# A change to a kernel

A Trainium2 kernel in raw Bass. Each change is traced through the code before it is run; then its result is given, and at the end why.

## The inputs

From the reference program:

~~~python
D_MODEL = 1024
BATCH = 1
SEQ = 512
DEPTH = 2
N_MEM = 256
HEAD_DIM = 64
MIX_WIDTH = 3 * D_MODEL // 4
MIX_HEADS = MIX_WIDTH // HEAD_DIM
MEM_HEADS = 4
MEM_WIDTH = MEM_HEADS * HEAD_DIM
NSA_KV_GROUPS = 4
NSA_GROUP_SIZE = MIX_HEADS // NSA_KV_GROUPS
KV_WIDTH = NSA_KV_GROUPS * HEAD_DIM
CMP_BLOCK = 32
CMP_STRIDE = 16
CMP_HIDDEN = 2 * HEAD_DIM
SEL_BLOCK = 64
SEL_TOPN = 16
WINDOW = 512
NSA_Q_BLOCK = 64
FORCE_SCORE = 1.0e4
NSA_IN = MIX_WIDTH + 6 * KV_WIDTH + 3 * MIX_HEADS + MEM_WIDTH
DECAY_LORA = 64
ICLR_LORA = 64
GATE_LORA = 160
RW_SHIFT = 3 * MIX_WIDTH + DECAY_LORA + ICLR_LORA + GATE_LORA
RW_IN = RW_SHIFT + MEM_WIDTH
GN_EPS = 64e-5
FFN_HIDDEN = -(-8 * D_MODEL // (3 * 256)) * 256
N_NSA = (DEPTH + 1) // 2
N_RWKV = DEPTH // 2
RMS_EPS = 1e-6
NEG_INF = -1e30
DEPTH_2 = 1
MEM_LEN = 256
D_MIX = D_MODEL
SSD_DIM = D_MIX // 2
SSD_HEAD_DIM = 64
SSD_HEADS = SSD_DIM // SSD_HEAD_DIM
SSD_GROUPS = 2
SSD_STATE = 64
CONV_K = 4
CHUNK = 128
SB_HEAD_DIM = 64
def setup_inputs(seed=0):
    out = dict(first_inputs(seed))
    for name, value in second_inputs(seed + 1).items():
        if name != "x":
            out[name + "_2"] = value
    return out
def setup_inputs(seed=0):
    import zlib
    import numpy as np
    out = dict(_drawn_inputs(seed))
    spreads = {}
    factors = {'norm_mem': 7.57,
     'rw_w2': 8.0,
     'rw_k_k': 2.924,
     'rw_lnx_b': 5.107,
     'norm_mix_g_2': 2.809,
     'conv_b_2': 4.397,
     'ssd_norm_g_2': 6.049,
     'sb_norm_g_2': 5.12,
     'norm_xa_g_2': 8.0,
     'norm_mem_g_2': 8.0,
     'norm_ff_g_2': 10.319,
     'final_g_2': 8.081}
    for name, (base, spread) in spreads.items():
        noise = np.random.default_rng([zlib.crc32(name.encode()), seed]).standard_normal(out[name].shape)
        drawn = base * np.exp(spread * noise) if base else spread * noise
        out[name] = __import__('jax').numpy.asarray(drawn.astype(out[name].dtype))
    for name, factor in factors.items():
        out[name] = (out[name] * factor).astype(out[name].dtype)
    return out
~~~

## The kernel

This version passes the check below. Parts that the changes do not touch are left out, as marked.

~~~python
import math
from contextlib import ExitStack
import numpy as np
import concourse.bass as bass
from concourse import mybir
F32 = mybir.dt.float32
F16 = mybir.dt.float16
BF16 = mybir.dt.bfloat16
ALU = mybir.AluOpType
ACT = mybir.ActivationFunctionType
AX = mybir.AxisListType
P = 128
D = 1024
KC = D // P
S = 512
TT = S // P
M = 256
# ... lines 18 to 40 left out
FFT = FF // P
EPS1, EPS2, EPS_GN = 1e-6, 1e-5, 64e-5
NSLOT = 3
# ... lines 44 to 53 left out
NBANK = 4
# ... lines 55 to 65 left out
        self.sem, self.names = sem, names
    def at(self, name, rnd):
        return rnd * len(self.names) + self.names.index(name) + 1
class Tile:
    def __init__(self, n, eng, order):
        self.n, self.bank, self.eng, self.order = n, n % NBANK, eng, order
        self.split = None
def block_stack(nc, a, out, upto=None):
    ctx = ExitStack()
    with ctx:
# ... lines 76 to 120 left out
        bank = [banks[:, i, :] for i in range(8)]
# ... lines 122 to 131 left out
        acc_full = sem("acc_full")
# ... lines 133 to 167 left out
        d_root = sem("d_root")
# ... lines 169 to 259 left out
        tiles, order = [], {"v": 0, "a": 0}
        def tile(eng):
            t = Tile(len(tiles), eng, order[eng])
            order[eng] += 1
            tiles.append(t)
# ... lines 265 to 271 left out
        def panel(*srcs):
            p = {"slot": len(panels) % NSLOT, "n": len(panels), "until": None}
            before = panels[-NSLOT]["level"] if len(panels) >= NSLOT else 0
            p["parts"] = [(f(wring[:, p["slot"], :]), src) for f, src in srcs]
            p["level"] = before + 16 * len(srcs)
# ... lines 277 to 287 left out
        def summed_panel(w_dram, pr, k0, kk):
            q = kk * P
            rows_of = lambda hf: slice((hf * FP + k0) * P, (hf * FP + k0 + kk) * P)
            cols_of = lambda n: slice((2 * pr + n) * P, (2 * pr + n) * P + P)
# ... lines 292 to 297 left out
            views = lambda u, cut: tuple(cut(four(t)) for t in (raw, w_hi[:, u["at"], :], w_lo[:, u["at"], :]))
            p["plain"], p["summed"] = plain_u, sum_u
            p["steps"] = []
            for u, cut, opens, sums in ((plain_u, lambda v: v[:, 0:3, :], True, None),
                                        (sum_u, lambda v: v[:, 0:4:3, :], True, "first"),
                                        (sum_u, lambda v: v[:, 1:3, :], False, "second")):
                st = dict(n=p["n"], slot=p["slot"], level=p["level"], m=len(splits), unit=u, opens=opens, sums=sums,
                          flat=views(u, cut), nsum=3 * nsummed[0], raw=four(raw))
# ... lines 306 to 314 left out
        def until_tile(p, t):
            if "m" in p:
                p["unit"]["read"] = (acc_full, t.n + 1)
                t.split = p["m"]
            else:
                p["until"] = (acc_full, t.n + 1)
# ... lines 321 to 332 left out
        for nm in ("norm1", "norm_mem", "norm2"):
            vrow(nm, a[nm].rearrange("l (k p) -> (l k) p", p=P), 2 * KC)
        for nm in ("final_norm", "final_g_2"):
            vrow(nm, a[nm].rearrange("(k p) -> k p", p=P), KC)
        for nm in ("norm_mix_g_2", "norm_xa_g_2", "norm_mem_g_2", "norm_ff_g_2"):
            vrow(nm, a[nm].rearrange("l (k p) -> (l k) p", p=P), KC)
        for nm in ("ssd_norm_g_2", "sb_norm_g_2"):
            vrow(nm, a[nm].rearrange("l (k p) -> (l k) p", p=P), 4)
        vrow("rw_mu", a["rw_mu"][:, 0:20 * P].rearrange("l (k p) -> (l k) p", p=P), 20)
        for nm in ("rw_w0", "rw_a0", "rw_k_k", "rw_k_a", "rw_lnx_w", "rw_lnx_b"):
            vrow(nm, a[nm].rearrange("l (k p) -> (l k) p", p=P), 6)
# ... lines 344 to 414 left out
        for gp in range(2):
            for r in range(3):
# ... lines 417 to 421 left out
                if len(nsa_jobs) == NBANK:
# ... lines 423 to 441 left out
        cmp_hid = [tile("v") for _ in range(2)]
# ... lines 443 to 447 left out
        for l in range(2):
# ... lines 449 to 451 left out
            jobs = []
            for c in range(2):
                t, mm, v = feature_tile(w, c * P, P, mn[l], "v", n=M)
                jobs.append((t, mm, kmT[l][:, c, :], v, None))
            w = columns(a["w_mem_kv"][l], M, M)
            t, mm, v = token_tile(w, 0, M, mn[l], range(2), "v")
            jobs.append((t, mm, vm[l][:, :, :], v, range(2)))
            mem_jobs.append(jobs)
        cmp_res = [tile("v") for _ in range(2)]
# ... lines 461 to 506 left out
        sides = [slice(0, HD), slice(HD, P)]
# ... lines 508 to 541 left out
        def residual(w_dram, h, k):
            jobs = []
            per_panel = PANEL // k
            for c0 in range(0, D, per_panel):
                w = columns(w_dram, c0, per_panel, k)
                for c in range(per_panel // P):
                    t, mm, v = feature_tile(w, c * P, P, h, "v", k=k)
                    jobs.append((t, mm, (c0 // P) + c, v))
            return jobs
        def residual_half(w_dram, h, k, hf):
            ts = [tile("v") for _ in range(4)]
# ... lines 553 to 557 left out
            return hf, ts, ps, h
# ... lines 559 to 561 left out
        for b in range(4):
            cs = slice(b * M, b * M + M)
# ... lines 564 to 581 left out
        def swiglu(l):
            nm = deferred(xT, hF, ("norm2", l * KC), [acc_a], rows=rsb[:, :])
            jobs = []
            wi = a["w_ffn_in"][l]
            for e_, b in enumerate(PAIRED):
# ... lines 587 to 589 left out
                jobs.append((feature_tile(w, 0, P, hF, "v"), feature_tile(w, P, P, hF, "v"), e_))
            return [nm, jobs, [], l]
        def out_pair(w_dram, pr):
            ts = [tile("v") for _ in range(2)]
            ps = [(summed_panel(w_dram, pr, k0, min(4, FP - k0)), k0, min(4, FP - k0)) for k0 in range(0, FP, 4)]
            b_ = [4, 6, 7, 5] if pr % 2 else [(ts[0].n + i) % NBANK for i in range(4)]
            return dict(n=pr, ts=ts, ps=ps, banks=[b_[0], b_[3], b_[1], b_[2]])
        ffn = [swiglu(0)]
        ffn[0][2] = [out_pair(a["w_ffn_out"][0], pr) for pr in range(4)]
        rT, kT7, vT7 = blk(0, 6), blk(6, 6), blk(12, 6)
        kkT, bT, bonT = blk(18, 6), blk(24, 6), blk(30, 6)
        lo, lo2, lo3, qm1 = blk(36)[:, 0, :], blk(37)[:, 0, :], blk(38)[:, 0, :], blk(39, 2)
        n1b = deferred(xT, hT, ("norm1", KC), [acc_a], rows=rsb[:, :])
        ffn[0].append(n1b)
        tzr = ntmp
        wr = a["rw_w_in"][0]
        rw_jobs = []
        def rw_panel(b):
            return columns(wr, b * M, M)
        def shift_job(w, c, j, m=P):
# ... lines 610 to 618 stand in the diff
                rp_tiles[i - LORA0].update(w=tile("a"), a=tile("a"), g=tile("a"))
            for j in range(JP):
                if RP0[j] + 1 == i:
                    rp_tiles[j]["n"] = tile("a")
            for j in range(JP):
                if BON0[j] == i:
                    rp_tiles[j]["b"] = tile("v")
        w = rw_panel(9)
        for c in range(2):
            shift_job(w, c, 18 + c)
        w = columns(wr, 2560, 32)
        shift_job(w, 0, 20, 32)
        w = columns(wr, 2592, M)
# ... lines 632 to 638 stand in the diff
                shift_job(w, c, 2 * b + c)
                rw_tiles(len(rw_jobs) - 1)
        rw_tiles(len(rw_jobs))
        shift_n = {j: n for n, j in enumerate(x[4] for x in rw_jobs if x[4] is not None)}
        lw = blk(14, 3)[:, :, :].rearrange("p a w -> p (a w)")
        lw2 = blk(10, 2)[0:32, :, :].rearrange("p a w -> p (a w)")[:, 0:MIX]
        lora_dmas = [(lw[0:64, 0:MIX], a["rw_w2"][0]), (lw[64:128, 0:MIX], a["rw_a2"][0]),
                     (lw[:, MIX:2 * MIX], a["rw_g2"][0, 0:P, :]), (lw2, a["rw_g2"][0, P:160, :])]
        att_stage["mem1"] = [len(groups)]
        mem_groups(1, qm1, (18, 20, 22, 30), (24, 26, 28), [bank[7], bank[7]])
        att_stage["mem1"].append(len(groups))
# ... lines 650 to 676 left out
        EARLY = NBANK
        wo_jobs[1], wo_early = [], []
        of_mix = lambda p_, k: mix[p_][:, k, :] if k < JP else hT[p_][:, k, :]
        for c0 in range(0, D, M):
            w = columns(a["w_o"][1], c0, M)
            for c in range(M // P):
# ... lines 683 to 685 left out
                prods = lambda ks: [(w[a_][:, k, c * P:c * P + P], of_mix(b_, k), w, k) for k in ks
                                    for a_, b_ in (("hi", 0), ("hi", 1), ("lo", 0))]
                if len(wo_early) < EARLY:
                    wo_early.append((t, v, prods((6, 7))))
                    wo_jobs[1].append((t, [(v, prods(range(JP)))], c0 // P + c, v))
                else:
                    wo_jobs[1].append((t, [(v, prods(range(KC)))], c0 // P + c, v))
        ffn.append(swiglu(1))
# ... lines 694 to 697 left out
        mem2_tiles = [tile("va"[k % 2]) for k in range(KC // 2)]
        until_tile(mem2_panel, mem2_tiles[-1])
        ffn[1][2] += [out_pair(a["w_ffn_out"][1], pr) for pr in range(2)]
        mem2_norm = deferred(memT2, mn2, ("norm_mem_g_2", 0), [blk(35)[:, 0, 0:M]], n=M, eps_col=1, rows=rsbm2, colr=rcol[:, 8:10])
        kxT, vx = blk(44, 4, M), blk(46, 2)
        mem2_jobs = []
        for b in range(2):
            w = columns(a["w_xk_2"][0], b * M, M)
            for c in range(2):
                t, mm, v = feature_tile(w, c * P, P, mn2, "v", n=M)
                mem2_jobs.append((t, mm, kxT[:, 2 * b + c, :], v, None))
        for b in range(2):
            w = columns(a["w_xv_2"][0], b * M, M)
            t, mm, v = token_tile(w, 0, M, mn2, range(2), "va"[b % 2])
            mem2_jobs.append((t, mm, vx[:, :, b * M:b * M + M], v, range(2)))
        ffn[1][2] += [out_pair(a["w_ffn_out"][1], pr) for pr in range(2, 4)]
        n1f = deferred(xT, hT, ("norm_mix_g_2", 0), [acc_a, acc_b], rows=r1row, colr=rcol[:, 0:TT], gains=("final_norm", 0))
        ffn[1].append(n1f)
# ... lines 716 to 718 left out
        z_jobs, conv_jobs, qkv_jobs = [], [], []
        for b in range(2):
            w = columns(wi2, b * M, M)
            for c in range(2):
                t, mm, v = feature_tile(w, c * P, P, hT, "v")
                z_jobs.append((t, mm, zT[:, 2 * b + c, :], v))
# ... lines 725 to 734 left out
        for c0, dst, sc in ((1288, q2, HD ** -0.5), (1800, k2, 1.0)):
            if dst is k2:
                xd_tiles = [tile("v") for _ in range(4)]
# ... lines 738 to 794 left out
        ff1_jobs = []
        for b in range(16):
            w = columns(a["w_ff1_2"][0], b * M, M)
            for c in range(2):
                t, mm, v = feature_tile(w, c * P, P, hF, "v")
                ff1_jobs.append((t, mm, 2 * b + c, v))
        ff2_halves = [residual_half(a["w_ff2_2"][0], hid, FFT, hf) for hf in range(2)]
        yT = blk(36, 8)
        n2f = deferred(xT, (yT,), ("final_g_2", 0), [acc_a], eps_col=1, colr=rcol[:, 0:TT])
        out_sb = blk(0, 4, D)
        out_tiles = [(tile("va"[i // TT]), i % TT, i // TT) for i in range(2 * TT)]
# ... lines 806 to 814 stand in the diff
                for w, k0, kk in pr["ps"]:
                    nread += 1
                    w["plain"]["read"] = (panel_read, nread)
                    if w is pr["ps"][-1][0]:
                        w["summed"]["read"] = (acc_full, pr["ts"][1].n + 1)
                    else:
                        nread += 1
                        w["summed"]["read"] = (panel_read, nread)
        for hf, ts, ps, h in ff2_halves:
            for w, k0, kk in ps:
                if w is ps[-1][0]:
                    until_tile(w, ts[-1])
# ... lines 827 to 829 left out
        def split_next(pairs, pr, i):
# ... lines 831 to 834 left out
            if pr["n"] < 3 and not (pairs is ffn[1][2] and pr["n"] == 1):
                return pairs[pr["n"] + 1]["ps"][0][0]["steps"][2]["m"]
            return splits_until(m + AHEAD, m)
        def read_out(eng, ts):
            for e, s_ in (("v", evac_v), ("a", evac_a)):
                n = [t.order for t in ts if t.eng == e]
                if n:
                    eng.wait_ge(s_, max(n) + 1)
# ... lines 843 to 864 left out
        jobs_of = lambda jobs: [j[0] for j in jobs]
        block = ctx.enter_context(nc.Block())
        @block.sync
        def _(sp):
# ... lines 869 to 878 left out
            for tt in range(TT):
                read_out(sp, [t for t, tt_, _ in out_tiles if tt_ == tt])
# ... lines 881 to 883 left out
        def _(pool):
# ... lines 885 to 922 left out
            for hf in range(2):
                s_ = slice(hf * HD, hf * HD + HD)
# ... lines 925 to 964 left out
            sums(ffn[0][0])
            sums(n1b)
# ... lines 967 to 989 left out
            sums(ffn[1][0])
            sums(mem2_norm)
            sums(n1f)
            read_out(pool, xd_tiles)
# ... lines 994 to 1002 left out
            for H in range(2 * TT):
                c, g = divmod(H, 2)
                gs, cs = slice(g * HD, g * HD + HD), slice(c * P, c * P + P)
# ... lines 1006 to 1027 left out
        def _(pe):
            mm = nc.tensor.matmul
            seen = set()
            def opened(t):
                if t.n >= NBANK and t not in own_bank:
                    read_out(pe, [tiles[t.n - NBANK]])
            def arrived(w):
                if w["n"] not in seen:
                    seen.add(w["n"])
                    if "m" in w:
                        pe.wait_ge(split_lo, w["m"] + 1)
                    else:
                        pe.wait_ge(landed[w["slot"]], w["level"])
            def products(t, sums, nm=None, between=None):
                opened(t)
                for x, (v, prods) in enumerate(sums):
                    if x and between is not None:
                        between()
                    for i, p in enumerate(prods):
                        if p[2] is not None:
                            arrived(p[2])
                        if nm is not None and (nm["j"], p[3]) not in seen:
                            seen.add((nm["j"], p[3]))
                            if p[3] < nm["k"]:
                                pe.wait_ge(nm["sem"], nm["c"] + p[3] + 1)
                        last = mm(v, p[0], p[1], start=(i == 0), stop=(i == len(prods) - 1))
                last.then_inc(acc_full, 1)
            def turned(t, views):
                opened(t)
                for v, src in views:
                    last = nc.tensor.transpose(v, src, ident[0:src.shape[0], 0:src.shape[0]])
                last.then_inc(acc_full, 1)
            def row_sums(dn):
                pe.wait_ge(d_sum, dn["a0"] + (dn["k"] - 1) * len(dn["accs"]))
                for i, acc in enumerate(dn["accs"]):
                    if dn["rows"] is not None:
                        last = mm(bank[(4, 6)[i]][:, 0:dn["n"]], ones[:], acc, start=True, stop=True)
                    if dn["colr"] is not None:
                        for tt in range(dn["n"] // P):
                            c = 8 * i + tt
                            last = mm(bank[5][:, c:c + 1], acc[:, tt * P:tt * P + P], ones[:, 0:1], start=True, stop=True)
                last.then_inc(d_part, 1)
            def gemm(jobs, nm=None, sums=None, at=0, then={}):
                for n, j in enumerate(jobs):
                    products(j[0], j[1], nm)
                    if n == at and sums is not None:
# ... lines 1074 to 1096 stand in the diff
                            for a_, b_ in ((0, 0), (0, 1), (1, 0)):
                                last = mm(v, wk[a_], pair_in[b_][k0 + k][:, st, :], start=b not in begun_banks,
                                          stop=(w is ps[-1][0] and k == kk - 1 and a_ == 1), skip_group_check=True)
                                begun_banks.add(b)
# ... lines 1101 to 1106 stand in the diff
                        product(w, w["plain"], 1, k0, kk, 0, x0, 0)
                        product(w, w["plain"], 2, k0, kk, 1, x2, 0)
                        product(w, w["plain"], 0, k0, kk, 6, x3, 0).then_inc(panel_read, 1)
                        pe.wait_ge(split_lo, w["steps"][1]["m"] + 1)
                        last = product(w, w["summed"], 0, k0, kk, 3, x0, 1)
                        if ends:
                            last.then_inc(first_done, 1)
                        product(w, w["summed"], 3, k0, kk, 4, x1, 1)
                        pe.wait_ge(split_lo, w["steps"][2]["m"] + 1)
                        last = product(w, w["summed"], 1, k0, kk, 5, x1, 0)
                        if ends:
                            last.then_inc(acc_full, 1)
                        product(w, w["summed"], 2, k0, kk, 2, x2, 1).then_inc(acc_full if ends else panel_read, 1)
            def split_sum(halves, h0):
                for hf, ts, ps, h in halves:
                    for t in ts:
                        opened(t)
                    for w, k0, kk in ps:
                        arrived(w)
                        if hf == 0:
                            pe.wait_ge(hid_lo, h0 + k0 + kk)
                        for c, t in enumerate(ts):
# ... lines 1129 to 1132 left out
                            if w is ps[-1][0]:
                                last.then_inc(acc_full, 1)
# ... lines 1135 to 1151 left out
            def begun(job, name, np_, outs):
                t, sums_, _, v = job
                pe.wait_ge(att_exp, max(g["n"] for g in groups[0:att_stage[name][1]] if g["n"] % 2 == t.bank // 2) + 1)
                pe.wait_ge(att_out, outs)
                opened(t)
                for i, p in enumerate(sums_[0][1][0:np_]):
                    arrived(p[2])
                    mm(v, p[0], p[1], start=(i == 0), stop=False, skip_group_check=True)
            def finished(job, np_):
                t, sums_, _, v = job
                rest = sums_[0][1][np_:]
                for i, p in enumerate(rest):
                    last = mm(v, p[0], p[1], start=False, stop=(i == len(rest) - 1), skip_group_check=True)
                last.then_inc(acc_full, 1)
            def attention(name, at=0, drain=[]):
# ... lines 1167 to 1179 left out
                def values(g):
# ... lines 1181 to 1186 left out
                    more = dict(skip_group_check=True)
# ... lines 1188 to 1209 left out
            arrived(x_panels[0])
            arrived(x_panels[1])
# ... lines 1212 to 1219 left out
            gemm(nsa_q, n1a, n1a, NBANK - 1)
            gemm(cmp_jobs)
            arrived(mem_panel)
# ... lines 1223 to 1226 left out
            for j in range(2):
                w, t = cmp_panels[j], cmp_hid[j]
                opened(t)
                arrived(w)
# ... lines 1231 to 1234 left out
                last.then_inc(acc_full, 1)
            gemm(mem_jobs[0], mem_norm[0], mem_norm[0])
            gemm(mem_jobs[1], mem_norm[1])
            for j in range(2):
                t = cmp_res[j]
                opened(t)
# ... lines 1241 to 1250 left out
                last.then_inc(acc_full, 1)
            pe.wait_ge(d_root, mem_norm[0]["r"] + 1)
# ... lines 1253 to 1269 left out
            gemm([gate_job])
            def first_scores():
                read_out(pe, jobs_of(nsa_jobs[0:-1]))
# ... lines 1273 to 1278 left out
            gemm(nsa_rest[0:-1], then={1: cmp_scores, 6: lambda: cmp_turned(cmp_turns[0]),
# ... lines 1280 to 1283 left out
            read_out(pe, jobs_of(nsa_jobs))
            attention("nsa", AHEAD_SCORES, [lambda n=n: begun(wo_jobs[0][n], "nsa", 18, 6) for n in range(NBANK)])
            pe.wait_ge(att_out, groups[att_stage["nsa"][1] - 1]["out0"] + 1)
            for j in wo_jobs[0][0:NBANK]:
                finished(j, 18)
            gemm(wo_jobs[0][NBANK:])
            def swiglu_pe(f):
                nm, jobs, halves, h0, then = f
                for g_, u_, j in jobs:
                    products(g_[0], g_[1], nm)
                    if j == 0:
                        row_sums(nm)
                    products(u_[0], u_[1])
                if f is ffn[1]:
                    arrived(mem2_panel)
                    for k, t in enumerate(mem2_tiles):
# ... lines 1300 to 1305 left out
            swiglu_pe(ffn[0])
            if upto == "l0":
                return
            def lora(j):
# ... lines 1310 to 1312 left out
                t, s_ = rp_tiles[j], slice(j * P, j * P + P)
# ... lines 1314 to 1318 left out
            def mem_scores(g):
                n = g["n"]
                if g is mem1[0]:
                    pe.wait_ge(evac_v, max(x[0].order for x in rw_jobs if x[4] is None) + 1)
# ... lines 1323 to 1333 left out
            def mem_values(g):
# ... lines 1335 to 1338 left out
                for t in range(2):
                    for w, u in enumerate(g["units"]):
                        last = mm(u["o"], u["v"][t], g["PT"][w][:, t * P:t * P + P], start=(t == 0), stop=(t == 1),
                                  skip_group_check=True)
# ... lines 1343 to 1351 left out
            def rw_pieces(i):
                if 0 <= i - LORA0 < JP:
                    lora(i - LORA0)
                k = i - ATT0
                if 0 <= k < 8:
                    mem_scores(mem1[k])
                if 0 <= k - 2 < 8:
                    mem_turn(mem1[k - 2])
                if 0 <= k - 3 < 8:
                    mem_values(mem1[k - 3])
                for j in range(JP):
                    if RP0[j] + 1 == i:
                        rp_norm(j)
# ... lines 1365 to 1371 stand in the diff
            read_out(pe, [rp_tiles[-1]["b"]])
            pe.wait_ge(rp_done, JP)
            halves2 = [slice(0, HD), slice(HD, P)]
            def small_mm(out_bank, lf, rf, pairs=range(JP), j0=0, c0=0):
                for j in pairs:
                    for hs in halves2:
                        o = c0 + (j - j0) * HD
                        last = mm(out_bank[hs, o:o + HD], lf(hs, j), rf(hs, j), start=True, stop=True)
                return last
            AR = arena[:, 0:24 * S].rearrange("p (w j t) -> p w j t", w=4, j=6)
            half = [range(0, 3), range(3, 6)]
            Tg = lambda w_: (lambda hs, j: T2[hs, j // 3, w_, j % 3 * HD:j % 3 * HD + HD])
            def gram(c, name, src, b0):
                for j in range(JP):
                    for hs in halves2:
                        o = bank[b0 + j // 3][hs, (j % 3) * P:(j % 3) * P + P]
                        cs = slice(c * CH, c * CH + CH)
                        last = mm(o.rearrange("p (w t) -> p w t", w=2), src[hs, j, cs], AR[hs, 0:4:3, j, cs], start=True, stop=True)
                last.then_inc(rc_t, 1)
            def tok(c, src, b_, turn=lambda hs: ident[hs, hs]):
                cs = slice(c * CH, c * CH + CH)
# ... lines 1393 to 1396 left out
            def wo_mem(early):
                for t, v, prods in early:
                    opened(t)
                    for i, p in enumerate(prods):
                        arrived(p[2])
                        mm(v, p[0], p[1], start=(i == 0), stop=False, skip_group_check=True)
            for c in range(NCH + 1):
                prep, d = c < NCH, c - 1
                e = d % 2
                ds = slice(d * CH, d * CH + CH)
# ... lines 1407 to 1470 left out
                        small_mm(bank[4 + h], Y, Tg(1), half[h], 3 * h).then_inc(rc_t, 1)
            pe.wait_ge(att_out, groups[att_stage["mem1"][1] - 1]["out0"] + 1)
            wo_mem(wo_early[0:1])
            gn_squared(NCH - 1)
            wo_mem(wo_early[1:])
            if upto == "gn":
                return
            pe.wait_ge(gn_lo, NCH)
            for t, sums_, _, v in wo_jobs[1][0:EARLY]:
                for i, p in enumerate(sums_[0][1]):
                    last = mm(v, p[0], p[1], start=False, stop=(i == 3 * JP - 1), skip_group_check=True)
# ... lines 1482 to 1488 stand in the diff
                pe.wait_ge(conv_a, 12)
                for c, t in enumerate(xd_tiles):
                    turned(t, [(bank[t.bank][:, k * P:k * P + P], xbc[:, k, c * P:c * P + P]) for k in range(4)])
                turned(bt_tile, [(bank[bt_tile.bank][:, c * P:c * P + P], xbc[:, 4, c * P:c * P + P]) for c in range(4)])
                pe.wait_ge(sd_v, 1)
                opened(ac_tile)
                mm(bank[ac_tile.bank][:, 0:32], triu[:], small[:, 1, :], start=True, stop=True)
                mm(bank[ac_tile.bank][:, 32:64], ones[:], small[:, 1, :], start=True, stop=True).then_inc(acc_full, 1)
                for g, t in enumerate(gram_tiles):
                    opened(t)
                    for c in range(TT):
                        cs = slice(c * P, c * P + P)
                        last = mm(bank[t.bank][:, cs], xbc[sides[g], 4, cs], xbc[sides[g], 5, cs], start=True, stop=True)
                    last.then_inc(acc_full, 1)
# ... lines 1503 to 1510 left out
            def ssd_out(c):
# ... lines 1512 to 1517 left out
                for h in range(SH):
                    last = mm(yo(h), XD[:, c, h * HD:h * HD + HD], MM_[h // 4][:, (h % 4) * P:(h % 4) * P + P],
                              start=(h % 4 < 2), stop=(c == 0), skip_group_check=True)
                for h in (0, 5, 2, 7, 4, 1, 6, 3) if c else ():
                    gs = slice(h // 4 * HD, h // 4 * HD + HD)
                    last = mm(yo(h), SST[gs, h % 4, :], CT[c % 2][gs, (h % 4) * P:(h % 4) * P + P], start=False, stop=True,
                              skip_group_check=True)
# ... lines 1525 to 1541 left out
            def later(u):
                p, js = unit_pair(u)
                pe.wait_ge(sb_soft, u + 1)
                more = dict(start=False, stop=False, skip_group_check=True)
# ... lines 1546 to 1564 left out
            def first_logits():
                read_out(pe, jobs_of(qkv_jobs[0:-4]))
                for u in range(2):
                    logits(u)
            gemm(qkv_jobs, then={3: ssd_tokens, len(qkv_jobs) - 2: first_logits})
            read_out(pe, xd_tiles + [bt_tile, ac_tile])
            read_out(pe, jobs_of(qkv_jobs[0:-1]))
# ... lines 1572 to 1574 left out
            read_out(pe, jobs_of(qkv_jobs[-1:]))
# ... lines 1576 to 1599 left out
            gemm(wout_jobs[0], nssd, then={0: lambda: sb_values(NP - 1)})
            gemm(wout_jobs[1], nsb, nsb)
            def xa_scores():
                read_out(pe, jobs_of(xq_jobs[0:1]))
                for g in groups[att_stage["xa"][0]:att_stage["xa"][0] + AHEAD_SCORES]:
                    scores(g)
            gemm(xq_jobs, n2b, n2b, then={2: xa_scores})
            read_out(pe, jobs_of(xq_jobs))
            attention("xa", AHEAD_SCORES, [lambda: None] + [lambda n=n: begun(wxo_jobs[n], "xa", 6, nout[0] - 2) for n in range(NBANK)])
            pe.wait_ge(att_out, nout[0])
            for j in wxo_jobs[0:NBANK]:
                finished(j, 6)
            gemm(wxo_jobs[NBANK:])
            gemm(ff1_jobs, n2c, n2c)
            split_sum(ff2_halves, 0)
            def turned_out(t, tt, kh):
# ... lines 1616 to 1618 left out
                last.then_inc(acc_full, 1)
            for t, tt, kh in out_tiles[0:TT]:
                opened(t)
# ... lines 1622 to 1624 left out
            row_sums(n2f)
            read_out(pe, [out_tiles[0][0]])
            turned_out(*out_tiles[-1])
        @block.scalar
        def _(act):
# ... lines 1630 to 1632 left out
            def split_to(m):
                while at[0] <= m:
                    w = splits[at[0]]
                    raw, hi, _ = w["flat"]
# ... lines 1637 to 1644 left out
            def tile_in(t):
                if t.split is not None:
                    split_to(splits_until(t.split + AHEAD, t.split))
                act.wait_ge(acc_full, t.n + 1)
# ... lines 1649 to 1652 left out
            def high(dn, k):
                if k == 0 and dn is n1a:
                    read_out(act, [vec_tile])
# ... lines 1656 to 1667 left out
            def root(dn):
                act.wait_ge(d_part, dn["p"] + 1)
                n, nt, sc = dn["n"], dn["n"] // P, 1.0 / (dn["k"] * P)
                pieces = []
                if dn["rows"] is not None:
                    pieces.append((dn["rows"], bank[4][:, 0:n]))
                if dn["colr"] is not None:
                    pieces.append((dn["colr"], bank[5][:, 0:nt]))
                for dst, src in pieces:
                    last = A(dst, src, ACT.Ln, scale=sc, bias=dn["bias"])
                link(last)
                for dst, src in pieces:
                    last = A(dst, dst, ACT.Exp, scale=-0.5)
                if dn in (n1a, mem_norm[0], mem2_norm):
                    link(last)
                    last = A(dn["colr"], dn["colr"], ACT.Copy, scale=1.0 / HS)
                return last
# ... lines 1685 to 1689 left out
            def added(jobs):
                def ready(k):
                    t = jobs[k][0]
# ... lines 1693 to 1695 left out
            def added_split(halves):
                def ready(k):
                    if k % 4 == 0:
                        for w, _, _ in halves[k // 4][2]:
# ... lines 1700 to 1707 left out
            def plain(jobs, then={}, n0=0):
                nlist = n0
                for i, (t, _, dst, v, sc) in enumerate(jobs):
# ... lines 1711 to 1717 left out
                    if i in then:
                        then[i]()
# ... lines 1720 to 1757 left out
            def scaled(k):
                read_out(act, [x_tiles[k]])
# ... lines 1760 to 1778 left out
            split_to(NBANK)
            root(n1a).then_inc(d_root, 1)
            plain(nsa_q)
            for t, _, _, _, _ in cmp_jobs:
# ... lines 1783 to 1786 left out
            prepare(mem_norm[0], lambda k: read_out(act, [mem_tiles[k // 2]]))
# ... lines 1788 to 1794 left out
            root(mem_norm[0]).then_inc(d_root, 1)
            plain(mem_jobs[0] + mem_jobs[1])
            act.wait_ge(d_root, 1)
# ... lines 1798 to 1821 left out
            def swiglu_act(f, jw):
                nm, jobs, pairs, l, then = f
                prepare(nm, added(jw))
                root(nm).then_inc(d_root, 1)
                for g_, u_, e_ in jobs:
# ... lines 1827 to 1832 left out
                split_to(pairs[0]["ps"][0][0]["steps"][2]["m"])
                pair_high(l, FP - 1)
                exp_ln()
                if f is ffn[1]:
                    for k, t in enumerate(mem2_tiles):
                        if t.eng == "a":
                            copy_out(t, memT2[:, 2 * k:2 * k + 2, :], bank[t.bank][:].rearrange("p (k m) -> p k m", k=2))
                    split_to(pairs[0]["ps"][1][0]["steps"][2]["m"])
                    prepare(mem2_norm, lambda k: read_out(act, [mem2_tiles[k // 2]]))
                def normed(pr):
                    for k in (2 * pr["n"], 2 * pr["n"] + 1):
                        act.wait_ge(evac_v, pr["ts"][k % 2].order + 1)
                        high(then, k)
                        if pr["n"] < 2 or f is ffn[0]:
                            square(then, k)
                for pr in pairs:
                    if pr["n"] == 2 and f is ffn[1]:
# ... lines 1850 to 1856 stand in the diff
                            if t.eng == "a":
                                by_token(t, dst, v, tts, 8)
# ... lines 1859 to 1864 stand in the diff
                        act.wait_ge(d_lo, mem2_norm["c"] + KC)
                    if pr["n"]:
                        act.wait_ge(evac_v, pairs[pr["n"] - 1]["ts"][1].order + 1)
                    act.wait_ge(first_done, 4 * l + pr["n"] + 1)
                    A(pair_t[:, 0:2, :], sets(bank[pr["banks"][0]][:]), ACT.Copy).then_inc(first_copied, 1)
                normed(pairs[3])
                if f is ffn[1]:
                    for k in range(4, KC):
                        square(then, k)
            if upto == "wo0":
                return
            swiglu_act(ffn[0], wo_jobs[0])
            if upto == "l0":
                return
            m = rw_jobs[0][0].split
            split_to(splits_until(m + AHEAD, m))
            root(n1b).then_inc(d_root, 1)
# ... lines 1882 to 1945 left out
            def rw_pieces(i):
                if i == LORA0 - 1:
                    lora_hidden()
                k = i - ATT0
                for j in range(JP):
                    if RP0[j] + 2 == i:
                        rp_factors(j)
                if 0 <= i - LORA0 < JP:
                    lora(i - LORA0)
                if 0 <= k - 2 < 8:
                    mem_copy(mem1[k - 2])
                for j in range(JP):
                    if RP0[j] == i:
                        rp_squares(j)
                if 0 <= k < 8:
                    mem_probs(mem1[k])
                for j in range(JP):
                    if RP0[j] + 1 == i:
                        rp_guard(j)
            n = 0
            for i, (t, _, dst, v, j, m) in enumerate(rw_jobs):
# ... lines 1967 to 1971 left out
                rw_pieces(i)
# ... lines 1973 to 2026 left out
            swiglu_act(ffn[1], wo_jobs[1])
            m = z_jobs[0][0].split
            split_to(splits_until(m + AHEAD, m))
            root(n1f).then_inc(nf_root, 1)
# ... lines 2031 to 2037 left out
            for n, (t, _, dst, v) in enumerate(z_jobs):
# ... lines 2039 to 2041 left out
            for n, (t, _, dst, v, c) in enumerate(conv_jobs):
# ... lines 2043 to 2130 left out
            for t, _, _, _ in wout_jobs[0]:
                split_to(splits_until(t.split + AHEAD, t.split))
            root(nsb).then_inc(d_root, 1)
            prepare(n2b, added(wout_jobs[1]))
            root(n2b).then_inc(d_root, 1)
# ... lines 2136 to 2138 left out
            root(n2c).then_inc(d_root, 1)
            for n, (t, _, j, v) in enumerate(ff1_jobs):
                split_to(splits_until(t.split + AHEAD, t.split))
                hidden(n)
            prepare(n2f, added_split(ff2_halves))
            root(n2f).then_inc(d_root, 1)
            act.wait_ge(d_root, n2f["r"] + 1)
# ... lines 2146 to 2151 left out
        def _(dve):
# ... lines 2153 to 2171 left out
            def tile_in(t):
                if t.split is not None:
                    split_to(splits_until(t.split + AHEAD, t.split))
                dve.wait_ge(acc_full, t.n + 1)
# ... lines 2176 to 2191 left out
            def plain(jobs, rows=rsb[:, :], c0=0, then={}, n0=0):
                back = None
                for i, (t, _, dst, v, sc) in enumerate(jobs):
# ... lines 2195 to 2213 left out
                    if i in then:
                        then[i]()
# ... lines 2216 to 2220 left out
            def add_residual(jobs, dn):
                for t, _, k, v in jobs:
# ... lines 2223 to 2227 left out
            def add_half(half, dn, scale=1.0):
                hf, ts, ps, h = half
                for w, _, _ in ps:
                    split_to(splits_until(w["m"] + AHEAD, w["m"]))
                for c, t in enumerate(ts):
# ... lines 2233 to 2311 left out
            split_to(NBANK - 1)
            def placed(n):
                t, _, dst, v, c = cmp_jobs[n]
# ... lines 2315 to 2317 left out
                for hf in range(2):
                    s_, nb = slice(hf * HD, hf * HD + HD), S // CS - hf
# ... lines 2320 to 2323 left out
            split_to(NBANK)
            dve.wait_ge(d_root, n1a["r"] + 1)
            plain(nsa_q)
            for n, (t, _, dst, v, c) in enumerate(cmp_jobs):
                split_to(splits_until(t.split + AHEAD, t.split))
                tile_in(t)
                for g in range(2):
                    gs = slice(g * HD, g * HD + HD)
# ... lines 2332 to 2359 left out
            dve.wait_ge(d_root, mem_norm[0]["r"] + 1)
# ... lines 2361 to 2368 left out
            def gates_in():
                t, _, v = gate_job
# ... lines 2371 to 2408 left out
            plain(nsa_rest, then={1: cmp_peaks, 2: cmp_shifted, 4: cmp_weights,
# ... lines 2410 to 2414 left out
            add_residual(wo_jobs[0], ffn[0][0])
# ... lines 2416 to 2427 left out
            def pair_added(l, pr):
                k = 2 * pr["n"]
                ts, (x0, x1, x2, x3) = pr["ts"], [sets(bank[b_][:]) for b_ in pr["banks"]]
                p1, p5, y_, u2, u3, c21, c22 = (pair_t[:, j, :] for j in range(7))
                dve.wait_ge(first_copied, 4 * l + pr["n"] + 1)
                dve.wait_ge(acc_full, ts[0].n + 1)
# ... lines 2434 to 2437 left out
                dve.wait_ge(acc_full, ts[1].n + 1)
# ... lines 2439 to 2443 left out
            def swiglu_dve(f):
                nm, jobs, pairs, l, then = f
                for g_, u_, e_ in jobs:
                    i, hf = divmod(e_, 2)
                    tile_in(g_[0])
                    if e_ == 0:
                        dve.wait_ge(d_root, nm["r"] + 1)
# ... lines 2451 to 2465 left out
                split_to(pairs[0]["ps"][0][0]["steps"][2]["m"])
                pair_low(l, FP - 1)
                if f is ffn[1]:
                    for k, t in enumerate(mem2_tiles):
                        if t.eng == "v":
                            copy_out(t, memT2[:, 2 * k:2 * k + 2, :], bank[t.bank][:].rearrange("p (k m) -> p k m", k=2))
                    split_to(pairs[0]["ps"][1][0]["steps"][2]["m"])
                    for k in range(KC):
                        low(mem2_norm, k)
                for pr in pairs:
                    if pr["n"] == 2 and f is ffn[1]:
                        m = mem2_jobs[0][0].split
                        split_to(splits_until(m + AHEAD, m))
                        low(then, 2)
                        low(then, 3)
                        dve.wait_ge(d_root, mem2_norm["r"] + 1)
                        plain(mem2_jobs, rsbm2, 8)
                        split_to(pr["ps"][0][0]["steps"][2]["m"])
                    for i in range(len(pr["ps"])):
                        split_to(split_next(pairs, pr, i))
                        if i == 0 and pr["n"] and not (pr["n"] == 2 and f is ffn[1]):
                            low(then, 2 * pr["n"] - 2)
                            low(then, 2 * pr["n"] - 1)
                    pair_added(l, pr)
                low(then, 6)
                low(then, 7)
            if upto == "wo0":
                return
            swiglu_dve(ffn[0])
            if upto == "l0":
                return
            shift_jobs = [x for x in rw_jobs if x[4] is not None]
            def mix_shifted(n):
                _, _, dst, _, j, m = shift_jobs[n]
# ... lines 2500 to 2548 left out
            def rw_pieces(i):
                k = i - ATT0
                if 0 <= k - 1 < 8:
                    mem_weigh(mem1[k - 1])
                if 0 <= k < 8:
                    mem_shape(mem1[k])
                for j in range(JP):
                    if RP0[j] + 1 == i:
                        rp_bound(j)
                for j in range(JP):
                    if BON0[j] == i:
                        rp_bonus(j)
                for j in range(JP):
                    if RP0[j] + 3 == i:
                        rp_keys(j)
                        rp_rest(j)
                if k - 3 in (3, 7):
                    mem_take((k - 3) // 4)
            n, pending = 0, None
            for i, (t, _, dst, v, j, m) in enumerate(rw_jobs):
                tile_in(t)
                if i == 0:
                    dve.wait_ge(d_root, n1b["r"] + 1)
# ... lines 2572 to 2582 left out
                rw_pieces(i)
            mix_shifted(pending)
            rw_pieces(len(rw_jobs))
# ... lines 2586 to 2597 left out
            GN_V = Steps(gn_v, "root", "gain")
# ... lines 2599 to 2604 left out
            def gn_gained(d):
                dve.wait_ge(gn_gain, JP)
                dve.wait_ge(gn_v, GN_V.at("root", d))
# ... lines 2608 to 2614 left out
            read_out(dve, [x["b"] for x in rp_tiles] + [x["g"] for x in rp_tiles])
            for c in range(NCH + 1):
                prep, d = c < NCH, c - 1
                ds = slice(d * CH, d * CH + CH)
# ... lines 2619 to 2681 left out
            add_residual(wo_jobs[1], ffn[1][0])
            swiglu_dve(ffn[1])
            m = z_jobs[0][0].split
# ... lines 2685 to 2707 left out
            for n, (t, _, dst, v) in enumerate(z_jobs):
# ... lines 2709 to 2713 left out
            for n, (t, _, dst, v, c) in enumerate(conv_jobs):
# ... lines 2715 to 2723 left out
            t, _, v = dt_job
# ... lines 2725 to 2759 left out
            def ssd_m(H):
                c, g = divmod(H, 2)
                dve.wait_ge(sc_e, H + 1)
                if H == 0:
                    read_out(dve, gram_tiles)
# ... lines 2765 to 2768 left out
            def ssd_finish(c):
                cs = slice(c * P, c * P + P)
# ... lines 2771 to 2775 left out
            def ssd_state(c):
                dve.wait_ge(sf_ty, c + 1)
                for g in range(2):
                    gs = slice(g * HD, g * HD + HD)
# ... lines 2780 to 2803 left out
            plain(qkv_jobs, then={0: ssd_steps, 3: ssd_tokens, len(qkv_jobs) - 2: first_softened})
# ... lines 2805 to 2841 left out
            for t, _, k, v in wout_jobs[0]:
                tile_in(t)
                V.tensor_tensor(xT[:, k, :], xT[:, k, :], v, ALU.add).then_inc(evac_v, 1)
            dve.wait_ge(d_root, nsb["r"] + 1)
            for n, (t, _, k, v) in enumerate(wout_jobs[1]):
# ... lines 2847 to 2856 left out
            dve.wait_ge(d_root, n2b["r"] + 1)
            plain(xq_jobs, then={2: lambda: [shape(g) for g in groups[att_stage["xa"][0]:att_stage["xa"][0] + AHEAD_SCORES]]})
            attention("xa", AHEAD_SCORES)
            add_residual(wxo_jobs, n2c)
            for n, (t, _, j, v) in enumerate(ff1_jobs):
                tile_in(t)
                if n == 0:
                    dve.wait_ge(d_root, n2c["r"] + 1)
# ... lines 2865 to 2873 left out
            add_half(ff2_halves[0], None, FF_SCALE ** -2)
            add_half(ff2_halves[1], None, FF_SCALE ** -2)
# ... lines 2876 to 2879 left out
            dve.wait_ge(d_root, n2f["r"] + 1)
# ... lines 2881 to 2899 left out
~~~

## The check

Each version is built for the chip and then run in the instruction-level simulator with its race detector on. The run must end, and the outputs must be finite and agree with the reference within bounds. A version can fail by a data race, a semaphore race, a deadlock, NaN or inf, wrong values, a read of memory that it has not written, or a refusal by the build. The simulator fills memory that was never written with NaN and refuses most reads of bytes that still belong to an earlier tile. The race detector takes semaphore waits and drains, with what follows from them, as order. Queue order serves between TensorE's matmuls and transposes, except in the row-tile case below; on another engine it does not order a compute instruction's write after an earlier compute instruction's read, whatever the distance. It also counts as data races, when nothing orders them, two engines on one PSUM bank and 32-partition quadrant, reads included; two matmuls from different row tiles of one tiling mode into one bank and quadrant; and two Pool instructions in which different Q7 cores both read or both write the same 16 partitions, the cores being counted from each operand's start partition. A wait on an engine's compute instruction covers its earlier compute instructions. Most reads of SBUF or PSUM bytes last written under another tensor's name are refused, padding included.

## Change 1, to the kernel above

~~~diff
--- before.py
+++ after.py
@@ -610,9 +610,9 @@
             dst = blk(j)[:, 0, :] if j < 18 else (lo, lo2, lo3)[j - 18][0:m, :]
             t, mm, v = feature_tile(w, c * P, m, hT, "v", m=m)
             rw_jobs.append((t, mm, dst, v, j, m))
-        LORA0, ATT0 = 4, 5
-        RP0 = (7, 9, 12, 14, 17, 18)
-        BON0 = (12, 13, 18, 19, 22, 23)
+        LORA0, ATT0 = 5, 5
+        RP0 = (7, 10, 12, 14, 17, 18)
+        BON0 = (12, 14, 18, 19, 22, 23)
         rp_tiles = [{} for _ in range(JP)]
         def rw_tiles(i):
             if 0 <= i - LORA0 < JP:
@@ -632,7 +632,7 @@
         for c in range(2):
             t, mm, v = feature_tile(w, c * P, P, hT, "v")
             rw_jobs.append((t, mm, qm1[:, c, :], v, None, HD ** -0.5))
-        rw_tiles(LORA0)
+        rw_tiles(len(rw_jobs) - 1)
         for b in (3, 0, 4, 6, 1, 5, 7, 2, 8):
             w = rw_panel(b)
             for c in range(2):
@@ -806,9 +806,12 @@
         for (t, _, _), b in zip(out_tiles[TT:], (4, 6, 7, out_tiles[0][0].bank)):
             t.bank = b
         own_bank = [nsa_q[NBANK][0], conv_jobs[0][0]]
-        for i, t in enumerate(ff2_halves[1][1]):
-            t.bank = 4 + i
-            own_bank.append(t)
+        for ts in (ff2_halves[1][1], mem2_tiles):
+            for i, t in enumerate(ts):
+                t.bank = 4 + i
+                own_bank.append(t)
+        for jobs in (rw_jobs, z_jobs, mem2_jobs):
+            own_bank += [j[0] for j in jobs[0:NBANK]]
         nread = 0
         for pairs in (ffn[0][2], ffn[1][2]):
             for pr in pairs:
@@ -1074,23 +1077,35 @@
                         row_sums(sums)
                     if n in then:
                         then[n]()
+            def gemm_ahead(jobs, nm, ks=6):
+                for cut in (slice(0, 3 * ks), slice(3 * ks, None)):
+                    for t, mm_, *_ in jobs:
+                        opened(t)
+                        v, prods = mm_[0]
+                        for p in prods[cut]:
+                            arrived(p[2])
+                            if (nm["j"], p[3]) not in seen:
+                                seen.add((nm["j"], p[3]))
+                                pe.wait_ge(nm["sem"], nm["c"] + p[3] + 1)
+                            last = mm(v, p[0], p[1], start=p is prods[0], stop=p is prods[-1], skip_group_check=True)
+                        if cut.stop is None:
+                            last.then_inc(acc_full, 1)
             def paired_sum(f):
                 nm, jobs, pairs, l, then = f
                 for pr in pairs:
                     ts, ps, (x0, x1, x2, x3) = pr["ts"], pr["ps"], pr["banks"]
+                    if pr["n"] == 1 and f is ffn[1]:
+                        read_out(pe, mem2_tiles)
+                        pe.wait_ge(d_root, mem2_norm["r"] + 1)
+                    if pr["n"] >= 2:
+                        read_out(pe, pairs[pr["n"] - 2]["ts"][0:1])
                     if pr["n"] == 2 and f is ffn[1]:
-                        gemm(mem2_jobs[0:1], mem2_norm)
-                        read_out(pe, pairs[1]["ts"][0:1])
-                        row_sums(mem2_norm)
-                        gemm(mem2_jobs[1:], mem2_norm)
-                    if pr["n"] == 2 and f is ffn[0] or pr["n"] == 3:
-                        read_out(pe, pairs[pr["n"] - 2]["ts"][0:1])
-                    if pr["n"] == 3 and f is ffn[1]:
-                        pe.wait_ge(d_root, mem2_norm["r"] + 1)
+                        gemm(mem2_jobs, mem2_norm)
                     begun_banks = set()
+                    before = NBANK if pr["n"] or f is ffn[0] else NBANK + len(mem2_tiles)
                     def product(w, u, i, k0, kk, st, b, hf):
                         if b not in begun_banks and (pr["n"] == 0 or pr["n"] == 2 and f is ffn[1]):
-                            read_out(pe, [tiles[ts[0].n - NBANK + (b - ts[0].n) % NBANK]])
+                            read_out(pe, [tiles[ts[0].n - before + (b - ts[0].n) % NBANK]])
                         v = bank[b][:, hf * M:hf * M + M]
                         for k in range(kk):
                             wk = w["w"](u, i, k)
@@ -1101,6 +1116,8 @@
                         return last
                     for w, k0, kk in ps:
                         ends = w is ps[-1][0]
+                        if ends and pr["n"] == 0 and f is ffn[1]:
+                            row_sums(mem2_norm)
                         if pr["n"] == 0:
                             pe.wait_ge(q_lo, l * FP + k0 + kk)
                         pe.wait_ge(split_lo, w["steps"][0]["m"] + 1)
@@ -1365,7 +1382,10 @@
                 for j in range(JP):
                     if BON0[j] == i:
                         rp_bonus(j)
-            gemm(rw_jobs, n1b, n1b, then={i: lambda i=i: rw_pieces(i) for i in range(len(rw_jobs))})
+            read_out(pe, ffn[0][2][2]["ts"][0:1])
+            gemm_ahead(rw_jobs[0:3], n1b)
+            row_sums(n1b)
+            gemm(rw_jobs[3:], then={i - 3: lambda i=i: rw_pieces(i) for i in range(3, len(rw_jobs))})
             rw_pieces(len(rw_jobs))
             if upto == "rp":
                 return
@@ -1482,7 +1502,9 @@
                 last.then_inc(acc_full, 1)
             gemm(wo_jobs[1][EARLY:])
             swiglu_pe(ffn[1])
-            gemm(z_jobs, n1f, n1f, 2)
+            read_out(pe, ffn[1][2][2]["ts"][0:1])
+            gemm_ahead(z_jobs[0:3], n1f)
+            gemm(z_jobs[3:], None, n1f)
             gemm(conv_jobs)
             gemm([dt_job])
             def ssd_tokens():
@@ -1850,7 +1872,6 @@
                         m = mem2_jobs[0][0].split
                         split_to(splits_until(m + AHEAD, m))
                         normed(pairs[1])
-                        root(mem2_norm).then_inc(d_root, 1)
                         act.wait_ge(d_root, mem2_norm["r"] + 1)
                         for t, _, dst, v, tts in mem2_jobs:
                             split_to(splits_until(t.split + AHEAD, t.split))
@@ -1859,6 +1880,8 @@
                         split_to(pr["ps"][0][0]["steps"][2]["m"])
                     for i in range(len(pr["ps"])):
                         split_to(split_next(pairs, pr, i))
+                        if i == 1 and pr["n"] == 0 and f is ffn[1]:
+                            root(mem2_norm).then_inc(d_root, 1)
                         if i == 0 and pr["n"] and not (pr["n"] == 2 and f is ffn[1]):
                             normed(pairs[pr["n"] - 1])
                     if f is ffn[1] and pr["n"] == 0:
~~~

### Trace

1. Hunks in order.
   - H1: LORA0 4→5, RP0[1] 9→10, BON0[1] 13→14.
   - H2: `rw_tiles(len(rw_jobs) - 1)`, which is i=4.
   - H3: mem2_tiles move to banks 4–7 and join own_bank, with the first four rw, z and mem2 jobs.
   - H4: `gemm_ahead`, and new waits and bank bookkeeping in `paired_sum`.
   - H5: `row_sums(mem2_norm)` moves into pair 0's last panel.
   - H6 and H7: the rw and z streams begin with `gemm_ahead` on three jobs.
   - H8: ACT's `root(mem2_norm)` moves to pair 0, i=1.

2. Tile numbering in H1/H2. Five jobs (18, 19, 20, two qm1) precede the call. `rw_tiles(4)` matches nothing now: 4-5 is negative, and no RP0+1 or BON0 equals 4. Lora tiles 0..5 are made after jobs 5..10, and PE and ACT run `lora(i - LORA0)` at the same i. Within one i, the tile order w, a, g, then n, is the order of ACT's lora, then rp_guard. Orders agree.

3. Are lora(j)'s inputs and successors placed properly? ACT runs `lora_hidden()` at i=4, one later than before, after lora(0)'s three shift jobs (0–2). Lora ends at i=10. Its weights lie in blk(10,2) and blk(14,3); k4 is job 15 and v2 is job 17, and the acc_full wait for those tiles covers lora's matmuls. No overwrite.

4. RP0 = 7,10,12,14,17,18 against lora at 5..10: each is later. Jobs: k0,k1 = 5,6; k2,k3 = 9,10; k4,k5 = 15,16. Job 6 is mixed well before i=10. Keys on DVE fall at RP0+3 = 10,13,15,17,20,21, and bonuses at 12,14,18,19,22,23, so bonus(1) at 14 follows keys(1) at 13, the same one-job gap as the earlier 12/13. v1 is job 12, mixed by 13.

5. Does the new order bound(2) then keys(1) on DVE at i=13 break a count or a temporary? The unchanged part already has bound(5) at 19 before keys(4) at 20, and bound(1) before keys(0). If temporaries alternate by j, squares(3) at 14 comes after rest(1) at 13. The bodies are left out; nothing printed contradicts the order.

6. mem2_tiles on banks 4–7 without `opened` waits. Who read those banks last? `row_sums(nm)` wrote bank 4 and ACT's root read it. DVE waits `d_root` at e_==0 before evacuating the first tile, and PE waits for evacuations over the following swiglu tiles. The d_root wait covers ACT's earlier reads, and evac_v covers DVE's earlier ones. The consumers use `bank[t.bank]`, evaluated after reassignment. The PE transpose lines are left out.

7. Pair 0 of ffn[1] on banks 0–3. `before` = 4+4 = 8. `ts[0].n - 8 + (b - ts[0].n) % 4` names one of the four swiglu tiles just ahead of mem2_tiles, whose number modulo 4 is b. That is the bank's true last user. For pair 0 of ffn[0] `before` is 4, as it was.

8. `row_sums(mem2_norm)` at the third panel (FP=11, so k0=0,4,8) overwrites banks 4 and 5, still mem2 tile banks. Are the copies out finished? It waits for `d_sum` to cover all eight squares. ACT's `prepare` waited `read_out` of each mem2 tile before its square, and Pool adds after the squares. So every PSUM read precedes it. Its start flag clears bits only in banks 4 and 5, as the Trainium skill on PSUM limits it to the written bank; pair 0 accumulates in 0–3.

9. Can this hang? PE needs panels 0 and 1 split first. ACT and DVE each call `split_to(pairs[0]["ps"][1][0]["steps"][2]["m"])` before the norm work, so both panels are covered. ACT then splits through `split_next` at i=0 and i=1 and takes root. Part of split_next is left out; the printed next-pair return suggests the current pair's panels before that. Panel 2's split buffers could need only reads of panels 0 and 1, which PE issues ahead of row_sums. DVE waits for this root only in pair 2. No cycle is visible.

10. Pair 1 writes banks 4–7. It waits `read_out(pe, mem2_tiles)` and `d_root` of mem2_norm, closing both the copies and ACT's reads of banks 4 and 5. d_part keeps its order: ffn nm, mem2_norm, n1f; and d_root keeps ffn nm before mem2_norm.

11. Pair 2 of ffn[1]: `read_out(pairs[0]["ts"][0:1])`, then six mem2 jobs on banks 0–3. Does ts[0]'s evacuation cover all four banks? pair_added's body is left out, but the retained pair 3 path starts all four banks on just that wait, and DVE waited first_copied before it. mem2 jobs 4 and 5 open on jobs 0 and 1. Pair 2's products then look back four tiles, to mem2 jobs 2–5, one per bank; read_out handles v and a.

12. rw start. PE waits for pair 2's ts[0]; rw_jobs[0..3] use four distinct banks in 0–3, pair 2's banks. Pair 3 remains on 4–7. In gemm_ahead the first pass takes prods 0..17, k=0..5 at three per k as the hi/lo product lists give; the second takes k=6,7. start is only on prods[0], stop only on the last, each group in its own bank. acc_full rises in tile order in the second pass.

13. Does PE need a split nobody performs before root? Jobs 0–2 touch split m and m+1. ACT calls `splits_until(m + AHEAD, m)` before root; DVE's `tile_in` does so before its acc_full wait. The old z stream had row_sums after job 2, also in panel m+1, behind the identical call, so that call reaches m+1. No deadlock.

14. `row_sums(n1b)` writes bank 4, one of pair 3's: its d_sum wait includes k=7's square, which `normed(pairs[3])` takes after evac_v of ts[1]. rw_jobs[3:] without nm is sound, since all eight k were waited in gemm_ahead. Dropped pieces 0..2 are empty; keys i-3 keep alignment. rw job 4 opens on job 0.

15. z: the same for pair 2 of ffn[1]. There are four z jobs; row_sums now follows z[3], whose panel is m+1. `conv_jobs[0]`, in own_bank, still follows that d_sum wait, so pair 3's reads are over. DVE's z evacuation waits nf_root, which z[3] no longer depends on.

16. Early root writes rsbm2 and rcol[:, 8:10] sooner, during pair 0. rcol 0:4 is n1f's, separate; rsbm2's definition is left out.

17. Forecast: every bank handover has a wait. The riskiest access is row_sums over banks 4 and 5 in pair 0, closed by `pe.wait_ge(d_sum, ...)`, and pair 1's rewrite by `pe.wait_ge(d_root, mem2_norm["r"] + 1)`. The remaining doubt is the unseen piece bodies. A pass is expected.

Verdict before the run: it passes the check (chance of passing: 85 in 100).

### Result

The version passed the check. It also gave the right result on a Trainium2 chip.

## Why change 1 passed

A near version deadlocked:

~~~text
DeadlockException: Deadlock detected!
simulate(): machine quiescent with 45 timeline(s) still parked — deadlock:
  core 0 I-16894: parked on SemWait { wait: SyncWait { sync_type: semaphore, id: 105, ant_name: Some("evac_v"), wait_mode: sem_ge_imm, wait_value: Some(102), wait_reg: None }, receive_overhead_ns: 8 }
[cut]
~~~

From that version to this one:

~~~diff
--- before.py
+++ after.py
@@ -612,6 +612,6 @@
             rw_jobs.append((t, mm, dst, v, j, m))
         LORA0, ATT0 = 5, 5
-        RP0 = (7, 9, 12, 14, 17, 18)
-        BON0 = (12, 13, 18, 19, 22, 23)
+        RP0 = (7, 10, 12, 14, 17, 18)
+        BON0 = (12, 14, 18, 19, 22, 23)
         rp_tiles = [{} for _ in range(JP)]
         def rw_tiles(i):
@@ -633,5 +633,5 @@
             t, mm, v = feature_tile(w, c * P, P, hT, "v")
             rw_jobs.append((t, mm, qm1[:, c, :], v, None, HD ** -0.5))
-        rw_tiles(LORA0)
+        rw_tiles(len(rw_jobs) - 1)
         for b in (3, 0, 4, 6, 1, 5, 7, 2, 8):
             w = rw_panel(b)
~~~

The easiest break is the tile bookkeeping, where each `tile(...)` call must have exactly one producer and one evacuation. Five jobs exist before the block loop, so `rw_tiles(len(rw_jobs) - 1)` is `rw_tiles(4)`. With `LORA0` = 5 it creates nothing, and the loop's first call, `rw_tiles(5)`, creates the w, a and g tiles of `rp_tiles[0]` once.

The near version kept `rw_tiles(LORA0)`, which is `rw_tiles(5)`, and the loop then called it again. `update` replaced the first three tiles, but `tiles` and `order["a"]` still counted them. Nothing fills or evacuates those three. Later `acc_full` and `evac_a` targets are therefore three above what real tiles supply, while `opened` waits for a tile only four back. The printed park on `evac_v` at 102 is likely downstream: an engine waits for a DVE evacuation that the stalled chain never reaches. The message names neither the instruction's engine nor the full cycle.

The near version also differed in `RP0[1]` and `BON0[1]`. No run separates these from the call, but no printed line makes 9 and 13 a cycle. The rule of one fill and one evacuation per tile comes from the code (`t.n + 1`, `max(n) + 1`). The moved PSUM accesses are held by the `d_sum`, `d_root` and `read_out` waits.

The trace in hindsight. Step 2 decided it: `rw_tiles(4)` matches nothing and lora tiles follow jobs 5 to 10. It did not say what a second creation would do, and step 17 named PSUM banks 4 and 5 as the riskiest place instead.

Step 5 is false in "the unchanged part already has" ... "bound(1) before keys(0)". `RP0[1]` changed: bound(1) is now at 11 and keys(0) at 10. Before, both fell at 10, with bound first.

Step 15's "no longer" is also wrong. The fourth z job's tile looked back four places, to a tile made before `z_jobs[0]`, so before the change z[3] waited neither for `nf_root` nor for a z evacuation. Its conclusion that no cycle arises there stands.

Steps 5, 6, 9, 11 and 16 leaned on left-out lines. The pass settles, for the simulator, the doubts over piece temporaries, `split_next`, ts[0]'s evacuation and the early root; the chip run separately gave the right result.

To carry over. When a constant that triggers tile creation moves, list every index at which the creating function is called and confirm that each tile is created once, because an overwritten tile still raises later semaphore targets.
